# A change to a kernel

A Trainium2 kernel in raw Bass. Each change is traced through the code before it is run; then its result is given, and at the end why.

## The inputs

From the reference program:

~~~python
D_MODEL = 1024
BATCH = 1
SEQ = 512
DEPTH = 1
MLSTM_HEADS = 4
MLSTM_HEAD_DIM = D_MODEL // 8
MLSTM_WIDTH = MLSTM_HEADS * MLSTM_HEAD_DIM
HGRN_HEADS = 4
HGRN_HEAD_DIM = D_MODEL // 8
HGRN_WIDTH = HGRN_HEADS * HGRN_HEAD_DIM
MIX_WIDTH = MLSTM_WIDTH + HGRN_WIDTH
CONV_WIDTH = 4
MLSTM_CHUNK = 64
HGRN_CHUNK = 16
D_FF = ((8 * D_MODEL // 3 + 255) // 256) * 256
FFN_RESIDUAL_WEIGHT = 0.5
EPS = 1e-6
N_MOD = 9
M_NEG = -1e30
PROJ_SPLITS = [MLSTM_WIDTH, MLSTM_WIDTH, MLSTM_WIDTH, MLSTM_WIDTH, 2 * MLSTM_HEADS,
               HGRN_WIDTH, HGRN_WIDTH, HGRN_WIDTH, HGRN_WIDTH]
PROJ_WIDTH = sum(PROJ_SPLITS)
PROJ_IDX = list(np.cumsum(PROJ_SPLITS)[:-1])
DEPTH_2 = 2
N_MIXERS = 2
D_FF_2 = 4 * D_MODEL
NORM_EPS = 1e-6
GLA_HEADS = 4
GLA_DK = D_MODEL // 2 // GLA_HEADS
GLA_DV = D_MODEL // GLA_HEADS
GLA_GATE_RANK = 16
GLA_TAU = 16.0
GLA_CHUNK = 64
GLA_IN = 2 * GLA_HEADS * GLA_DK + 2 * D_MODEL + GLA_GATE_RANK
DIFF_HEADS = 8
DIFF_DV = 2 * DIFF_DH
Q_BLOCK = 128
def setup_inputs(seed=0):
    out = dict(first_inputs(seed))
    for name, value in second_inputs(seed + 1).items():
        if name != "x":
            out[name + "_2"] = value
    return out
def setup_inputs(seed=0):
    import zlib
    import numpy as np
    out = dict(_drawn_inputs(seed))
    spreads = {}
    factors = {'ffn1_pre_g': 4.922,
     'ffn1_post_g': 6.568,
     'mix_pre_g': 2.886,
     'mix_post_g': 3.35,
     'mlstm_conv_b': 64.0,
     'mlstm_norm_g': 20.392,
     'hgrn_lb_logits': 2.69,
     'hgrn_norm_g': 4.793,
     'ffn2_pre_g': 5.425,
     'ffn2_post_g': 7.495,
     'gla_b_a_2': 4.99,
     'gla_b_r_2': 8.0,
     'gla_norm_g_2': 5.782,
     'diff_lambda_2': 2.817,
     'diff_subln_g_2': 6.263}
    for name, (base, spread) in spreads.items():
        noise = np.random.default_rng([zlib.crc32(name.encode()), seed]).standard_normal(out[name].shape)
        drawn = base * np.exp(spread * noise) if base else spread * noise
        out[name] = __import__('jax').numpy.asarray(drawn.astype(out[name].dtype))
    for name, factor in factors.items():
        out[name] = (out[name] * factor).astype(out[name].dtype)
    return out
~~~

## The kernel

This version passes the check below. Parts that the changes do not touch are left out, as marked.

~~~python
import math
from collections import deque
from contextlib import ExitStack
import numpy as np
import concourse.bass as bass
from concourse import mybir
S = 512
D = 1024
NT = D // 128
EPS = 1e-6
NRAW = 6
NW = 4
NTMP = 8
FFN_GROUPS = (8, 6, 8)
HALVED = {"gla": 3, "mlp0": 3, "diff": 3, "mlp1": 2}
# ... lines 16 to 45 left out
    at, out = 0, {}
# ... lines 47 to 50 left out
def constants():
# ... lines 52 to 70 left out
    for n, h in enumerate(LEVELS):
# ... lines 72 to 76 left out
        self.make, self.sem, self.count, self.at, self.emptied = make, {}, {}, {}, {}
# ... lines 78 to 91 left out
    def on(self, kind, *key):
        if self.rehearsal:
            return None, 1
        return self.sem[kind], self.at[kind, key]
class Banks:
# ... lines 97 to 99 left out
    def begin(self):
        self.turn, self.before = deque(range(len(self.tiles))), {}
    def take(self, key, hold):
        b = self.turn.popleft()
        if not hold:
            self.turn.append(b)
        before, self.before[b], self.of[key] = self.before.get(b), key, b
        return self.tiles[b], before
    def let_go(self, key):
        self.turn.append(self.of[key])
    def at(self, *key):
        return self.tiles[self.of.get(key, 0)]
    def next(self):
        b = self.turn[0]
        return self.tiles[b], self.before.get(b)
# ... lines 115 to 117 left out
    def wait_ge(self, sem, value):
        if sem is None:
            return
        if self.seen.get(sem.name, 0) < value:
            self.seen[sem.name] = value
            self.engine.wait_ge(sem, value)
class Rehearsal:
    def matmul(self, *operands, **settings):
        return self
# ... lines 127 to 136 left out
def half_of(ap, t):
    return ap[:, 256 * t:256 * t + 256] if len(ap.shape) == 2 else ap[:, 2 * t:2 * t + 2, :]
def d4(ap):
    return ap.rearrange("p (j t) -> p j t", j=4)
def plan(k, dram):
    lin, ada, marks = [], {}, {}
    def add_units(name, tag, i0, i1, width=1024):
        for i in range(i0, i1):
            lin.append((name, i, tag, width))
            marks[tag] = len(lin)
    def add(name, tag, width=1024):
        add_units(name, tag, 0, dram[name].shape[0], width)
    for b, n in (("ffn1", 3), ("mix", 0), ("ffn2", 3)):
        if b == "mix":
            for part in MIX_ORDER:
                add_units("w_" + part[0], part[0], part[1], part[2], 256 if part[0] == "mif" else 1024)
# ... lines 153 to 158 left out
    for layer in range(2):
        if layer == 0:
            for part in ("gq", "ga", "gk", "gv", "gr", "go"):
# ... lines 162 to 168 stand in the diff
            if g:
                add(f"{b}_dn{g - 1}", f"{b}_dn{g - 1}")
        add(f"{b}_dn3", f"{b}_dn3")
    stream = []
    for vs, start, end in ADA_PLAN:
        todo = [(v, n) for v in vs for n in range(8)]
        a, b = marks[start] if start else 0, marks[end]
        for n, x in enumerate(todo):
            ada.setdefault(a + n * (b - a) // len(todo), []).append(x)
    ada[3] = [x for n in range(4) for x in ada.pop(n, [])]
    for n, u in enumerate(lin):
# ... lines 180 to 185 stand in the diff
            u = what
        elif what[1] == 7:
            k.complete.setdefault(u + 1, []).append(what[0])
class Engine:
    def __init__(self, k, e):
        self.k, self.e, self.w, self.sig, self.u, self.ahead = k, e, Once(e), k.sig, 0, deque()
# ... lines 192 to 195 left out
class Pe(Engine):
    def bank(self, *key, hold=False):
        tile, before = self.k.banks.take(key, hold)
        if before is not None and not self.sig.rehearsal:
            self.w.wait_ge(*self.sig.on(self.sig.emptied[before][0], *self.sig.emptied[before][1]))
        return tile
    def linear(self, tag, x, order=range(8), kts=None):
        w, sig, e, k = self.w, self.sig, self.e, self.k
        xh, xl, lo, st = x
        u = self.count(tag)
        out = self.bank("u", u)
        w.wait_ge(*sig.on("wlo", u))
        order = list(order if kts is None else range(kts))
        for kt in order:
            w.wait_ge(*sig.on(lo, *st, kt))
            self.three(out, u, kt, xh[:, kt, :], xl[:, kt, :], kt == order[0], kt == order[-1])
# ... lines 212 to 219 stand in the diff
        if last:
            mm.then_inc(*self.sig.up(kind, u))
    def quadrants(self, tag, st):
# ... lines 223 to 225 left out
        slot, times = k.slot("lin", u)
        w.wait_ge(k.s_raw[slot], 16 * times)
        for kt in range(NT):
            q = kt % 4
            w.wait_ge(*self.sig.on("yfull", st, kt))
            mm = self.e.matmul(out[32 * q:32 * q + 32, :], k.raw[:, slot, 32 * kt:32 * kt + 32], k.tm(kt)[:, 0:S],
                               start=kt < 4, stop=kt >= 4)
        mm.then_inc(*self.sig.up("lin", u))
    def last_units(self, st, tag, x, ready, many):
        w, sig = self.w, self.sig
        us = [self.count(tag) for _ in range(many)]
        for t in range(2):
            for i, u in enumerate(us):
                out = half_of(self.bank("u" if t else "half", u), t)
                w.wait_ge(*sig.on("wlo", u))
                for kt in range(NT):
# ... lines 242 to 245 left out
                    xh, xl = x(kt)
                    w.wait_ge(*sig.on(*ready, kt))
                    self.three(out, u, kt, half_of(xh, t), half_of(xl, t), kt == 0, kt == 7, "lin" if t else "half")
    def first_units(self, tags, x, hi, before):
        w, sig, e, k = self.w, self.sig, self.e, self.k
        xh, xl, lo, st = x
        us = [self.count(tag) for tag in tags]
        outs = {u: self.bank("u", u) for u in us[0:2]}
        def high(kt, u, t):
# ... lines 255 to 266 stand in the diff
        for t in range(2):
            for kt in range(NT):
                if (t, kt) == (0, 3):
                    self.half_totals(before, 1)
                if (t, kt) == (0, 6):
                    self.half_spread(before, 1)
# ... lines 273 to 278 left out
            if t == 0:
                outs[us[2]] = self.bank("u", us[2])
# ... lines 281 to 284 left out
        k, w, sig = self.k, self.w, self.sig
# ... lines 286 to 299 left out
    def pair(self, tags, x, hi, order=range(8), hook=None):
        w, sig, e, k = self.w, self.sig, self.e, self.k
        xh, xl, lo, st = x
        us = [self.count(tag) for tag in tags]
        outs = [self.bank("u", u) for u in us]
        order = list(order)
        for kt in order:
            if hook:
                hook(kt)
            w.wait_ge(*sig.on(hi, *st, kt))
# ... lines 310 to 321 stand in the diff
        w, sig, e, k = self.w, self.sig, self.e, self.k
        xh, xl, lo, st = x
        outs = [self.bank("t", self.u, j) for j in range(4)]
        for kp in range(4):
            u = self.count(tag)
            w.wait_ge(*sig.on("wlo", u))
            for j in range(4):
                for k2 in range(2):
# ... lines 330 to 336 stand in the diff
                if kp == 3 and j < 3:
                    mm.then_inc(*sig.up("tok", u - 3, j))
            mm.then_inc(*sig.up("lin", u))
    def four(self, tags, x, hi, early, lag, between=None):
        w, sig, e, k = self.w, self.sig, self.e, self.k
        xh, xl, lo, st = x
        us = [self.count(tag) for tag in tags]
        outs = [self.bank("u", u) for u in us]
        def high(kt, group):
            w.wait_ge(*sig.on(hi, *st, kt))
            c = slice(128 * kt, 128 * kt + 128)
# ... lines 348 to 358 stand in the diff
        groups = (us[0:early], us[early:])
        for n in range(NT + lag):
            for kt, group in zip((n, n - lag), groups):
# ... lines 362 to 379 left out
        w, sig, k = self.w, self.sig, self.k
# ... lines 381 to 385 left out
        for kt in range(8):
# ... lines 387 to 389 left out
    def warm(self, n):
        out, before = self.k.banks.next()
        self.w.wait_ge(self.k.s_cst, 16)
        if before is not None and not self.sig.rehearsal:
            self.w.wait_ge(*self.sig.on(self.sig.emptied[before][0], *self.sig.emptied[before][1]))
        for _ in range(n):
            self.e.matmul(out, self.k.ones, self.k.cst[:, 0:S], start=True, stop=True)
    def column(self, out, col, sq, first, last, js=range(4)):
        for j in js:
            mm = self.e.matmul(out[:, col + j:col + j + 1], sq[:, 128 * j:128 * j + 128], self.k.one,
                               start=first and j == js[0], stop=last and j == js[-1])
        return mm
    def rows(self, key, tiles):
        k = self.k
        out = self.bank("rows", *key)
        for q, t in enumerate(tiles):
# ... lines 406 to 418 left out
    def bridge(self, st):
        w, sig, k = self.w, self.sig, self.k
        out, two = self.bank("S", st), self.bank("S2", st)
# ... lines 422 to 424 left out
        self.column(two, 0, k.tm(0), True, False)
# ... lines 426 to 428 left out
        self.column(two, 0, k.tm(1), False, False)
        w.wait_ge(*sig.on("czsum", st))
        self.column(two, 4, k.tm(6), False, True).then_inc(*sig.up("tot", "two", st))
# ... lines 432 to 434 left out
        self.warm(1)
# ... lines 436 to 442 left out
    def root(self, st, warm=2):
        if warm:
            self.warm(warm)
        self.w.wait_ge(*self.sig.on("rrow", st))
        self.spread(("R", st), self.k.rs, 0)
        if warm:
            self.warm(warm)
    def ffn(self, st, counts, gated):
        k = self.k
        y = (k.yhi, k.ylo, "ylo", (st,))
        def up(g):
            tag, n = f"{st}_up{g}", counts[g] * (2 if gated else 1)
            done = 0
            if g == 0:
                done = 4 if gated else 3
# ... lines 458 to 467 left out
        def down(g):
            a = (k.ahi[st][g % 2], k.alo[st][g % 2], "alo", (st, g))
            last = not gated and g == len(counts) - 1
# ... lines 471 to 485 left out
        w, sig, e, k = self.w, self.sig, self.e, self.k
# ... lines 487 to 515 left out
        w, sig, e, k = self.w, self.sig, self.e, self.k
# ... lines 517 to 520 left out
        at = 0
# ... lines 522 to 529 left out
    def mix(self):
        w, sig, e, k = self.w, self.sig, self.e, self.k
# ... lines 532 to 636 left out
        x = (k.yhi, k.ylo, "ylo", ("mixx",))
        order = [4, 5, 6, 7, 0, 1, 2, 3]
        self.pair(["wout", "wout"], x, "yhi", order, lambda kt: mlstm_spreads() if kt == 0 else None)
        for _ in range(6):
            self.linear("wout", x, order)
        self.bridge("mix")
    def gla(self):
        w, sig, e, k = self.w, self.sig, self.e, self.k
        y = (k.yhi, k.ylo, "ylo", ("gla",))
# ... lines 646 to 691 left out
        x = (k.yhi, k.ylo, "ylo", ("glax",))
        self.pair(["go", "go"], x, "yhi", hook=second)
        for _ in range(6 - HALVED["gla"]):
            self.linear("go", x)
        self.last_units("gla", "go", lambda kt: (k.yhi[:, kt, :], k.ylo[:, kt, :]), ("ylo", "glax"), HALVED["gla"])
    def diff(self):
        w, sig, e, k = self.w, self.sig, self.e, self.k
        y = (k.yhi, k.ylo, "ylo", ("diff",))
        self.first_units(["dqkv"] * 3, y, "yhi", "mlp0")
        self.linear("dqkv", y)
# ... lines 702 to 716 stand in the diff
                return
            h = n // 3
            out = self.bank("vt", h)
            w.wait_ge(*sig.on("vcopy", h))
            for j in range(4):
                c = slice(128 * j, 128 * j + 128)
                mm = e.transpose(out[:, c], k.tm(7)[:, c], k.ident)
            mm.then_inc(*sig.up("vt", h))
        for n, kt in k.d_before[0:4]:
            part(n, kt)
        turn(2)
        for n, kt in k.d_before[4:]:
            part(n, kt)
        def softmaxes(s, h, i):
            wd = 128 * (i + 1)
            outs = [self.bank("ds", s, c) for c in range(2)]
            w.wait_ge(*sig.on("rope", 2 * h))
            w.wait_ge(*sig.on("rope", 2 * h + 1))
            for c in range(2):
                rows = slice(64 * c, 64 * c + 64)
                e.matmul(outs[c][:, 0:wd], k.dq[rows, h, 128 * i:128 * i + 128], k.dk[rows, h, 0:wd],
                         start=True, stop=True).then_inc(*sig.up("dscore", s, c))
        def turned(s, h, i):
            out = self.bank("dt", s)
            w.wait_ge(*sig.on("dcomb", s))
            for j in range(i + 1):
                c = slice(128 * j, 128 * j + 128)
                mm = e.transpose(out[:, c], k.dp[:, s % 3, 0, c], k.ident)
            mm.then_inc(*sig.up("dturn", s))
        def values(s, h, i):
            out = self.bank("do", h, hold=True) if i == 0 else k.banks.at("do", h)
# ... lines 748 to 753 left out
            if i == 3:
                k.banks.let_go(("do", h))
# ... lines 756 to 767 left out
        for s in range(34):
            if s < 32:
                softmaxes(s, *divmod(s, 4))
            now = k.d_parts[s]
            cut = len(now) // 2
            for n, kt in now[:cut]:
                part(n, kt)
# ... lines 775 to 778 left out
            for n, kt in now[cut:]:
                part(n, kt)
# ... lines 781 to 788 left out
        for n, kt in k.d_parts[34]:
            part(n, kt)
        norm_columns(7)
# ... lines 792 to 804 stand in the diff
        self.w.wait_ge(k.s_cst, 16)
        self.row_of_c()
        self.warm(3)
        self.totals("start")
        self.root("start", 0)
        self.warm(2)
# ... lines 811 to 816 left out
        self.diff()
# ... lines 818 to 820 left out
class Act(Engine):
# ... lines 822 to 824 left out
    def prep_to(self, u):
        k, w = self.k, self.w
        while self.ready <= min(u, len(k.lin) - 1):
            n = self.ready
            if k.lin[n][2] in QUADRANTS:
                self.ready += 1
                continue
# ... lines 832 to 840 stand in the diff
        u = self.ahead.popleft() if self.ahead else self.count(tag)
        self.prep_to(u + NW - 1)
        return u
    def four(self, tags):
        self.ahead.extend([self.count(tag) for tag in tags])
        self.prep_to(self.ahead[0] + NW)
    def pair(self, tags, hook=None):
        us = [self.count(tag) for tag in tags]
        self.prep_to(us[0] + NW - 1)
        if hook:
            hook()
        self.prep_to(us[0] + NW)
        return us
    def tokens(self, tag, kind, first, dst):
        us = [self.count(tag) for _ in range(4)]
        self.prep_to(us[0] + NW + 1)
        for j in range(4):
            self.w.wait_ge(*(self.sig.on("tok", us[0], j) if j < 3 else self.sig.on("lin", us[3])))
            self.e.activation(dst(j), self.k.banks.at("t", us[0], j), self.k.ACT.Copy).then_inc(
                *self.sig.up(kind, first[0], first[1] + j, bank=("t", us[0], j)))
        self.prep_to(us[0] + NW + 2)
# ... lines 862 to 870 left out
    def last_units(self, st, g, tag, nx=None, v_shift=None):
        k, w, sig, e = self.k, self.w, self.sig, self.e
        first = NT - HALVED[st]
        us = [self.count(tag) for _ in range(first, NT)]
        self.prep_to(us[-1])
        def squared(n, t):
            w.wait_ge(*sig.on("acc", st, g, n, t))
            w.wait_ge(*sig.on("sqadd", st, n - 3, *((t,) if n - 3 >= first else ())))
            self.square("sq", (st, n, t), half_of(k.tm(5 + (n - 1) % 3)[:, 0:S], t), half_of(k.h[:, n, :], t))
        def root(t):
            c = slice(2 * t, 2 * t + 2)
# ... lines 882 to 884 left out
        def high(n, t):
            w.wait_ge(*sig.on("scaled", nx, n, t))
            w.wait_ge(*sig.on("mod", v_shift))
            e.activation(half_of(k.yhi[:, n, :], t), half_of(k.tm(n)[:, 0:S], t), k.ACT.Identity,
# ... lines 889 to 891 left out
        if nx:
            self.prep_to(us[-1] + 1)
        for n in range(first, NT):
            squared(n, 0)
        root(0)
        if nx is None:
            for n in range(first, NT):
# ... lines 899 to 902 left out
        self.prep_to(us[-1] + 2)
# ... lines 904 to 906 left out
        self.prep_to(us[-1] + 3)
# ... lines 908 to 914 left out
        self.prep_to(us[-1] + 4)
# ... lines 916 to 918 left out
        k, w, sig = self.k, self.w, self.sig
# ... lines 920 to 942 left out
    def prenorm(self, st, sums, v_shift):
        k, w, sig = self.k, self.w, self.sig
        def whole(n):
            w.wait_ge(*sig.on("ylo", st, n))
# ... lines 947 to 964 left out
        k, w, sig = self.k, self.w, self.sig
# ... lines 966 to 972 left out
    def ffn(self, st, counts, gated):
        k, w, sig, e = self.k, self.w, self.sig, self.e
        fn = k.ACT.Silu if gated else k.ACT.Relu
        before = []
        def up(g):
            for i in range(counts[g]):
                tag, first = f"{st}_up{g}", (g, i) == (0, 0)
# ... lines 980 to 984 left out
                if len(before) >= 4:
                    w.wait_ge(*sig.on("alo", *before[-4]))
# ... lines 987 to 991 left out
                if g >= 2 and i == 0:
                    w.wait_ge(*sig.on("lin", k.last[f"{st}_dn{g - 2}"]))
                e.activation(k.ahi[st][g % 2][:, i, :], buf, k.ACT.Copy).then_inc(*sig.up("ahi", st, g, i))
        def down(g):
            for n in range(NT - HALVED[st] if not gated and g == 3 else NT):
# ... lines 997 to 1001 left out
                if g == len(counts) - 1:
                    if n == NT - 1:
                        self.prep_to(self.u + NW - 2)
                    w.wait_ge(*sig.on("acc", st, g, n))
# ... lines 1006 to 1020 left out
        k, w, sig, e = self.k, self.w, self.sig, self.e
# ... lines 1022 to 1036 left out
    def mix(self):
        k, w, sig, e, F = self.k, self.w, self.sig, self.e, self.k.ACT
# ... lines 1039 to 1123 left out
        def gate(unit=self.unit):
# ... lines 1125 to 1153 left out
        w.wait_ge(*sig.on("lin", k.last["mo"]))
# ... lines 1155 to 1163 left out
        us = self.pair(["wout", "wout"], mlstm_normed)
# ... lines 1165 to 1172 left out
    def gla(self):
        k, w, sig, e, F = self.k, self.w, self.sig, self.e, self.k.ACT
# ... lines 1175 to 1223 left out
        def heads_normed(a, b):
            w.wait_ge(*sig.on("lin", k.last["gr"]))
# ... lines 1226 to 1240 left out
        us = self.pair(["go", "go"], lambda: heads_normed(4, 8))
        for n in range(NT - HALVED["gla"]):
            if n >= 2:
                self.unit("go")
            w.wait_ge(*sig.on("acc", "gla", 0, n))
            self.square_end("gla", n)
    def diff(self):
        k, w, sig, e, F = self.k, self.w, self.sig, self.e, self.k.ACT
# ... lines 1249 to 1281 left out
        for n, kt in k.d_before:
# ... lines 1283 to 1288 left out
        def head(h):
            w.wait_ge(*sig.on("dval", 4 * h + 3))
            e.activation(k.dq[:, h, :], k.banks.at("do", h), F.Copy).then_inc(*sig.up("ho", "d", h, bank=("do", h)))
# ... lines 1292 to 1295 left out
        for s in range(34):
# ... lines 1297 to 1310 left out
            if 1 <= s < 33:
                wd = 128 * ((s - 1) % 4 + 1)
                w.wait_ge(*sig.on("dturn", s - 1))
                if s >= 3:
                    w.wait_ge(*sig.on("dval", s - 3))
                e.activation(k.daT[:, (s - 1) % 2, 0:wd], k.banks.at("dt", s - 1)[:, 0:wd], F.Copy).then_inc(
# ... lines 1317 to 1324 stand in the diff
                row_root(0)
            if s == 26:
                row_root(1)
            if s == 31:
                row_root(2)
            if s >= 5 and s % 4 == 1:
                head(s // 4 - 1)
# ... lines 1332 to 1339 stand in the diff
        for n in range(0, NT, 2):
            e.dma_start(k.h[:, n, :], k.dram["x"][:, n, :]).then_inc(k.s_tile[n], 16)
        w.wait_ge(k.s_par, 16)
# ... lines 1343 to 1362 left out
        self.last_units("mlp0", 3, "mlp0_dn3", "diff", 15)
        self.diff()
        self.last_units("diff", 0, "do", "mlp1", 18)
        self.ffn("mlp1", [8] * 4, False)
        self.last_units("mlp1", 3, "mlp1_dn3")
class Dve(Engine):
# ... lines 1369 to 1371 left out
    def prep_to(self, u):
        k, w, sig, e, ALU = self.k, self.w, self.sig, self.e, self.k.ALU
        place = k.place["lin", min(u, len(k.lin) - 1)]
        while self.pos <= place:
            n = self.pos
            self.pos += 1
            kind, what = k.stream[n]
            raw = k.raw[:, n % NRAW, :]
            if kind == "lin":
                for v in k.complete.get(what - 4, []):
                    self.need(v)
                if k.lin[what][2] in QUADRANTS:
# ... lines 1384 to 1390 stand in the diff
    def ada(self, v, n):
        k, w, sig = self.k, self.w, self.sig
        at = 8 * v + n
        if v < 2:
            raw = k.first_ada[v][n]
            w.wait_ge(k.s_first[n], 32)
        else:
            slot, times = k.slot("ada", (v, n))
            raw = k.raw[:, slot, :]
            w.wait_ge(k.s_raw[slot], 16 * times)
        w.wait_ge(*sig.on("crow", 1 if v < 9 else 2))
        self.e.scalar_tensor_tensor(raw, raw, 1.0, k.crow[:, :], k.ALU.mult, k.ALU.mult,
# ... lines 1403 to 1413 left out
    def unit(self, tag):
        u = self.ahead.popleft() if self.ahead else self.count(tag)
        self.prep_to(u + NW - 1)
        return u
    def four(self, tags):
        self.ahead.extend([self.count(tag) for tag in tags])
        self.prep_to(self.ahead[0] + NW)
    def pair(self, tags, hook=None):
        us = [self.count(tag) for tag in tags]
        self.prep_to(us[0] + NW - 1)
        if hook:
            hook()
        self.prep_to(us[0] + NW)
        return us
    def tokens(self, tag):
        us = [self.count(tag) for _ in range(4)]
        self.prep_to(us[0] + NW + 2)
# ... lines 1431 to 1437 left out
    def last_units(self, st, g, tag, v_gate, nx=None, pre=None, v_shift=None, v_scale=None):
        k, w, sig, e, ALU = self.k, self.w, self.sig, self.e, self.k.ALU
        A = k.coef[:, 0:8]
        first = NT - HALVED[st]
        us = [self.count(tag) for _ in range(first, NT)]
        self.prep_to(us[-1])
        def added(n, t):
            if g:
                w.wait_ge(*sig.on("acc", st, g - 1, n))
            self.gated(st, g, n, us[n - first], v_gate, t)
# ... lines 1448 to 1451 left out
        def scaled(n, t):
# ... lines 1453 to 1455 left out
            e.scalar_tensor_tensor(half_of(k.tm(n)[:, 0:S], t), half_of(k.h[:, n, :], t),
                                   A[:, n:n + 1] if nx else k.pc("final_g_2", n), half_of(k.banks.at("R", st, t), t), ALU.mult,
# ... lines 1458 to 1460 left out
        def low(n, t):
            key = (nx, n) if t else (nx, n, 0)
            w.wait_ge(*sig.on("yhi", *key))
            e.scalar_tensor_tensor(half_of(k.ylo[:, n, :], t), half_of(k.tm(n)[:, 0:S], t),
                                   k.mod[:, 8 * v_shift + n:8 * v_shift + n + 1], half_of(k.f(k.yhi[:, n, :]), t),
                                   ALU.add, ALU.subtract).then_inc(*sig.up("ylo", *key))
        for n in range(first, NT - 1):
# ... lines 1468 to 1486 left out
        self.prep_to(us[-1] + 1)
# ... lines 1488 to 1513 left out
    def first_norm(self, g):
        k, w, sig, e, ALU = self.k, self.w, self.sig, self.e, self.k.ALU
        A, one = k.coef[:, 0:8], k.coef[:, 8:16]
        w.wait_ge(k.s_par, 16)
        e.tensor_scalar(one, k.pc("ada_b", 8, 8), 1.0, None, ALU.add).then_inc(*sig.up("bias1"))
# ... lines 1519 to 1528 left out
        def low(n):
            w.wait_ge(*sig.on("yhi", "ffn1", n))
            e.scalar_tensor_tensor(k.ylo[:, n, :], k.tm(n)[:, 0:S], k.mod[:, n:n + 1], k.f(k.yhi[:, n, :]), ALU.add,
                                   ALU.subtract).then_inc(*sig.up("ylo", "ffn1", n))
# ... lines 1533 to 1564 left out
    def add(self, st, n, buf):
        k, w, sig = self.k, self.w, self.sig
        if n > 1:
            w.wait_ge(*sig.on("dsum", st, n - 1))
        self.e.tensor_tensor(k.tm(0)[:, 0:S], k.tm(0)[:, 0:S], buf, k.ALU.add).then_inc(*sig.up("dsum", st, n))
    def bridge_product(self, st, n, z):
        k, w, sig, e = self.k, self.w, self.sig, self.e
# ... lines 1572 to 1583 left out
    def bridge(self, st, nx, z, g, v_shift, v_scale):
        k, w, sig, e, ALU = self.k, self.w, self.sig, self.e, self.k.ALU
        A, C = k.coef[:, 0:8], k.coef[:, 8:16]
        r, total, t, two = k.rs[:, 0:4], k.rs[:, 8:12], k.rs[:, 12:16], k.banks.at("S2", st)
# ... lines 1588 to 1593 left out
        w.wait_ge(*sig.on("tot", "two", st))
        w.wait_ge(*sig.on("rrow", st))
        e.tensor_tensor(t, two[:, 4:8], r, ALU.mult).then_inc(*sig.up("ssum", "step", st, 0))
        w.wait_ge(*sig.on("ssum", "step", st, 0))
        e.scalar_tensor_tensor(t, two[:, 0:4], 2.0, t, ALU.mult, ALU.add).then_inc(
# ... lines 1599 to 1615 left out
        def low(n):
            w.wait_ge(*sig.on("yhi", nx, n))
            e.scalar_tensor_tensor(k.ylo[:, n, :], k.tm(n)[:, 0:S], k.mod[:, 8 * v_shift + n:8 * v_shift + n + 1],
                                   k.f(k.yhi[:, n, :]), ALU.add, ALU.subtract).then_inc(*sig.up("ylo", nx, n))
# ... lines 1620 to 1639 left out
    def gated(self, st, g, n, u, v_gate, t=None):
        k, w = self.k, self.w
        self.need(v_gate)
        w.wait_ge(*self.sig.on("mod", v_gate))
        w.wait_ge(*self.sig.on("half" if t == 0 else "lin", u))
        h, y = k.h[:, n, :], k.banks.at("half" if t == 0 else "u", u)
        if t is not None:
            h, y = half_of(h, t), half_of(y, t)
        self.e.scalar_tensor_tensor(h, y, k.mod[:, 8 * v_gate + n:8 * v_gate + n + 1], h, k.ALU.mult, k.ALU.add).then_inc(
            *self.sig.up("acc", st, g, n, *(() if t is None else (t,)), bank=("half" if t == 0 else "u", u)))
    def ffn(self, st, counts, gated, v_gate, post_g=None):
        k, w, sig, e, ALU = self.k, self.w, self.sig, self.e, self.k.ALU
        at = 0
        def up(g):
            nonlocal at
            for i in range(counts[g]):
                tag, first = f"{st}_up{g}", (g, i) == (0, 0)
# ... lines 1657 to 1665 left out
                e.tensor_tensor(buf, buf, k.banks.at("u", u) if gated else buf, ALU.mult).then_inc(
# ... lines 1667 to 1670 left out
        def down(g):
            for n in range(NT - HALVED[st] if not gated and g == 3 else NT):
                u = self.unit(f"{st}_dn{g}")
                if not gated:
                    if g:
                        w.wait_ge(*sig.on("acc", st, g - 1, n))
                    self.gated(st, g, n, u, v_gate)
                elif g:
                    if g == 1:
                        w.wait_ge(*sig.on("yac", st, n))
                    else:
                        w.wait_ge(*sig.on("acc", st, g - 1, n))
# ... lines 1683 to 1688 left out
                    if g == 2:
                        w.wait_ge(*sig.on("acc", st, g, n))
# ... lines 1691 to 1698 left out
    def to_y(self, st, n, src):
        self.w.wait_ge(*self.sig.on("yhi", st, n))
        hi, lo = self.k.x_in(st, n)
        self.e.tensor_tensor(lo, d4(src) if len(hi.shape) == 3 else src, self.k.f(hi),
                             self.k.ALU.subtract).then_inc(*self.sig.up("ylo", st, n))
    def decay(self, st, q, kk, fd, forget, bg):
        k, w, sig, e, ALU = self.k, self.w, self.sig, self.e, self.k.ALU
# ... lines 1706 to 1741 left out
        k, w, sig, e, ALU = self.k, self.w, self.sig, self.e, self.k.ALU
# ... lines 1743 to 1838 left out
        def gate(unit=self.unit):
# ... lines 1840 to 1888 left out
        us = self.pair(["wout", "wout"], mlstm_normed)
# ... lines 1890 to 1897 left out
    def gla(self):
        k, w, sig, e, ALU = self.k, self.w, self.sig, self.e, self.k.ALU
# ... lines 1900 to 1905 left out
        e.memset(chunks, 1.0).then_inc(*sig.up("gls", "one", 0))
        w.wait_ge(*sig.on("gls", "one", 0))
        e.memset(chunks.rearrange("p (n t) -> p n t", t=64)[:, :, 0:1], 0.0).then_inc(*sig.up("gls", "one", 1))
        z, l = [k.tm(2 + i)[:, 0:S] for i in range(4)], [k.gf[:, i, :] for i in range(4)]
        gks = [self.unit("gk"), self.unit("gk")]
        for i in range(4):
# ... lines 1912 to 1914 left out
            w.wait_ge(*sig.on("gls", "one", 1))
# ... lines 1916 to 1965 left out
        us = self.pair(["go", "go"], second)
        for n in range(NT - HALVED["gla"]):
            self.gated("gla", 0, n, us[n] if n < 2 else self.unit("go"), 11)
    def diff(self):
        k, w, sig, e, ALU = self.k, self.w, self.sig, self.e, self.k.ALU
# ... lines 1971 to 1980 left out
        for n, part in enumerate((PI_A, PI_B, PI_C)):
            w.wait_ge(*sig.on("dang", 3 + n))
            e.scalar_tensor_tensor(ang, kf, -part, ang, ALU.mult, ALU.add).then_inc(*sig.up("dang", 4 + n))
# ... lines 1984 to 2017 left out
        for n, kt in k.d_before:
            if kt == 7:
                self.unit("dqkv")
        def variance(g):
            first = sum(k.dsizes[:g])
            last, n = first + k.dsizes[g] - 1, 4 * k.dsizes[g]
            sums = k.dsum[:, 4 * first:4 * first + n]
            w.wait_ge(*sig.on("dcm", 4 * last + 3, 1))
            e.scalar_tensor_tensor(sums, sums, EPS, sums, ALU.mult, ALU.mult).then_inc(*sig.up("deps", g))
            w.wait_ge(*sig.on("deps", g))
            w.wait_ge(*sig.on("hcol", "d", last))
# ... lines 2029 to 2037 left out
        for s in range(34):
# ... lines 2039 to 2054 left out
            if s < 32:
# ... lines 2056 to 2061 left out
                                       ALU.mult).then_inc(*sig.up("dcm", s, 1))
                w.wait_ge(*sig.on("dcm", s, 1))
                e.scalar_tensor_tensor(p[:, 0, 0:wd], p[:, 1, 0:wd], m[:, 7:8], p[:, 0, 0:wd], ALU.mult,
# ... lines 2065 to 2074 stand in the diff
                self.to_y("diffx", hh, k.dq[:, hh, :])
        variance(3)
        row_root(3)
# ... lines 2078 to 2084 stand in the diff
        self.ffn("ffn1", FFN_GROUPS, True, 2, pc("ffn1_post_g", 0, 8))
        self.bridge("ffn1", "mix", lambda n: k.yac["ffn1"][:, n, :], pc("mix_pre_g", 0, 8), 3, 4)
        self.mix()
# ... lines 2088 to 2093 left out
        self.last_units("mlp0", 3, "mlp0_dn3", 14, "diff", pc("norm_g_2", 16, 8), 15, 16)
        self.diff()
        self.last_units("diff", 0, "do", 17, "mlp1", pc("norm_g_2", 24, 8), 18, 19)
        self.ffn("mlp1", [8] * 4, False, 20)
        self.last_units("mlp1", 3, "mlp1_dn3", 20)
class Pool(Engine):
    def squares(self, st):
        k, w, sig, ALU = self.k, self.w, self.sig, self.k.ALU
        total = k.tm(4)[:, 0:S]
        first = NT - HALVED[st]
        w.wait_ge(*sig.on("sq", st, 0))
        for n in range(1, first):
# ... lines 2106 to 2110 left out
        for t in range(2):
            for n in range(first, 7):
                w.wait_ge(*sig.on("sq", st, n, t))
                w.wait_ge(*sig.on("sqadd", st, n - 1, *((t,) if n > first else ())))
                self.e.tensor_tensor(half_of(total, t), half_of(total, t), half_of(k.tm(5 + (n - 1) % 3)[:, 0:S], t),
                                     ALU.add).then_inc(*sig.up("sqadd", st, n, t))
    def bridge(self, st):
        k, w, sig, ALU = self.k, self.w, self.sig, self.k.ALU
        for n in range(1, 7):
            for kind, total in (("sq", 4), ("cz", 6)):
                w.wait_ge(*sig.on(kind, st, n))
                w.wait_ge(*(sig.on(kind + "add", st, n - 1) if n > 1 else sig.on(kind, st, 0)))
                acc = k.tm(total)[:, 0:S]
                self.e.tensor_tensor(acc, acc, k.tm(total + 1)[:, 0:S], ALU.add).then_inc(*sig.up(kind + "add", st, n))
# ... lines 2125 to 2127 left out
    def decay(self, st, kk, fd, forget, kin):
        k, w, sig = self.k, self.w, self.sig
        end = 63 if st == "gla" else 0
        for h in range(4 if st == "gla" else 0):
            kv = kk[:, h, :].rearrange("p (b i) -> p b i", i=64)
            last = fd[:, h, :].rearrange("p (b i) -> p b i", i=64)[:, :, 63]
            w.wait_ge(*sig.on("score", st, h, -1))
            w.wait_ge(*sig.on(forget, h))
            self.e.tensor_tensor(kv, kv, bc(last, 64, 2), k.ALU.mult).then_inc(*sig.up("kdec", st, h, -1))
        for n, hh in enumerate(k.levels[st][:-1]):
# ... lines 2138 to 2149 left out
    def program(self):
        k, w, sig, e, ALU = self.k, self.w, self.sig, self.e, self.k.ALU
# ... lines 2152 to 2165 left out
        w.wait_ge(*sig.on("ylo", "gla", 0))
# ... lines 2167 to 2182 left out
        self.squares("diff")
        self.squares("mlp1")
class Sp(Engine):
    def program(self):
        k, w, sig, e = self.k, self.w, self.sig, self.e
# ... lines 2188 to 2191 left out
        for n in range(NT):
# ... lines 2193 to 2195 left out
            for u in ((0,), (1,), (), (2,), (3,), (), (), ())[n]:
                e.dma_start(k.raw[:, u, :], k.dram["ffn1_up0"][u]).then_inc(k.s_raw[u], 16)
        for n, (kind, what) in enumerate(k.stream):
            slot = n % NRAW
            if n < 4:
                continue
            if n >= NRAW:
                kind0, what0 = k.stream[n - NRAW]
                if kind0 == "lin":
                    w.wait_ge(*sig.on("lin" if k.lin[what0][2] in QUADRANTS else "wlo", what0))
                else:
                    w.wait_ge(*sig.on("ada", *what0))
            if kind == "ada":
                v, i = what
                src = k.dram["ada"][v, i] if v < 9 else k.dram["ada_2"][v - 9, i]
                e.dma_start(k.raw[:, slot, :], src).then_inc(k.s_raw[slot], 16)
                continue
            name, i, tag, width = k.lin[what]
            e.dma_start(k.raw[:, slot, 0:width], k.dram[name][i]).then_inc(k.s_raw[slot], 16)
            if what == 4:
                e.dma_start(k.msk[:, :, :].rearrange("p n t -> p (n t)"), k.dram["msk"]).then_inc(k.s_msk, 16)
            if what == k.first["dqkv"] + NW - 1:
                w.wait_ge(*sig.on("ylo", "diff", 0))
                e.dma_start(k.tm(0)[:, 0:S].bitcast(k.i32), k.dram["pos"]).then_inc(k.s_pos, 16)
        for t in range(2):
            for n in range(NT):
                w.wait_ge(*sig.on("final", n, t))
                e.dma_start(half_of(k.out[n], t), half_of(k.tm(n)[:, 0:S], t)).then_inc(k.s_tile[n], 16)
        for n in range(NT):
            w.wait_ge(k.s_tile[n], 48)
def build_program(nc, dram, out):
# ... lines 2227 to 2232 left out
    with ExitStack() as ctx:
# ... lines 2234 to 2239 left out
        k.ylo = sb("ylo", [128, NT, S], f32r)
        k.raw = sb("raw", [128, NRAW, 1024])
        k.whi = sb("whi", [128, NW, 1024], f32r)
        k.wlo = sb("wlo", [128, NW, 1024], f32r)
# ... lines 2244 to 2266 left out
        with ExitStack() as s:
            first = sb("first", [128, 2, NT, 1024], fp32, s)
            k.first_ada = [[first[:, v, n, :] for n in range(NT)] for v in range(2)]
# ... lines 2270 to 2316 left out
        k.sig = Signals(sem)
        k.ident = k.cst[:, IDENT:IDENT + 128]
        k.ones = k.cst[:, ONES:ONES + 128]
        k.one = k.cst[:, ONES:ONES + 1]
# ... lines 2321 to 2323 left out
        k.dgroups = [(g, n, n == size - 1) for g, size in enumerate(k.dsizes) for n in range(size)]
        six = [(d4(dxh[:, h, :]), dxl[:, :, 128 * h:128 * h + 128]) for h in range(6)]
        k.x_in = lambda st, kt: six[kt] if st == "diffx" and kt < 6 else (k.yhi[:, kt, :], k.ylo[:, kt, :])
# ... lines 2327 to 2336 stand in the diff
        k.levels = {"mix": ALL_LEVELS, "gla": GLA_LEVELS}
        k.row_scale = {"h": 1 / 128, "g": 1 / 256, "d": 1 / 128}
        plan(k, dram)
        k.place = {x: n for n, x in enumerate(k.stream)}
        k.slot = lambda kind, what: (k.place[kind, what] % NRAW, k.place[kind, what] // NRAW + 1)
        tags = [x[2] for x in k.lin]
        k.first = {t: tags.index(t) for t in tags}
        k.last = {t: len(tags) - 1 - tags[::-1].index(t) for t in tags}
        for part in (Pe, Act, Dve, Pool, Sp):
            part(k, Rehearsal()).program()
# ... lines 2347 to 2372 left out
def lay_out(x):
# ... lines 2374 to 2396 left out
    for b in ("ffn1", "ffn2"):
        gate, up, down = (x[f"{b}_w_{p}"][0] for p in ("gate", "up", "down"))
        for g in range(3):
            c = slice(128 * sum(FFN_GROUPS[:g]), 128 * sum(FFN_GROUPS[:g + 1]))
# ... lines 2401 to 2417 left out
    d["w_gr"] = by_feature(w[:, 2048:3072])
    d["w_ga"] = by_quadrant(np.concatenate([w[:, 3072:3088], w[:, 0:16]], 1))
    d["w_go"] = by_feature(x["gla_w_o_2"][0])
# ... lines 2421 to 2426 stand in the diff
            c = slice(1024 * g, 1024 * g + 1024)
            d[f"mlp{layer}_up{g}"] = by_feature(w1[:, c])
# ... lines 2429 to 2443 left out
~~~

## The check

Each version is built for the chip and then run in the instruction-level simulator with its race detector on. The run must end, and the outputs must be finite and agree with the reference within bounds. A version can fail by a data race, a semaphore race, a deadlock, NaN or inf, wrong values, a read of memory that it has not written, or a refusal by the build. The simulator fills memory that was never written with NaN and refuses most reads of bytes that still belong to an earlier tile.

## Change 1, to the kernel above

~~~diff
--- before.py
+++ after.py
@@ -162,7 +162,9 @@
                 add("w_" + part, part, 256 if part == "ga" else 1024)
         else:
             add("w_dqkv", "dqkv")
-            add("w_do", "do")
+            add("w_do0", "do0", 512)
+            add("w_do1", "do1", 512)
+            add_units("w_do", "do", NT - HALVED["diff"], NT)
         b = f"mlp{layer}"
         for g in range(4):
             add(f"{b}_up{g}", f"{b}_up{g}")
@@ -180,6 +182,17 @@
         stream.append(("lin", n))
         stream += [("ada", x) for x in ada.get(n, [])]
     k.lin, k.stream = lin, stream
+    k.home, k.before, at = [], [], 0
+    holds = {}
+    for u, (name, i, tag, width) in enumerate(lin):
+        halves = (0,) if tag in ("do0", "do1") else (0, 1)
+        at += at % 2 * (len(halves) - 1)
+        k.home.append((at // 2 % NW, 512 * (at % 2)))
+        spots = [(at + i) % (2 * NW) for i in halves]
+        k.before.append(sorted({holds[x] for x in spots if x in holds}))
+        for x in spots:
+            holds[x] = u
+        at += len(halves)
     k.complete, u = {}, -1
     for kind, what in stream:
         if kind == "lin":
@@ -212,8 +225,9 @@
         return u
     def three(self, out, u, kt, xh, xl, first, last, kind="lin"):
         e, k = self.e, self.k
-        c = slice(128 * kt, 128 * kt + 128)
-        wh, wl = k.whi[:, u % NW, c], k.wlo[:, u % NW, c]
+        slot, at = k.home[u]
+        c = slice(at + 128 * kt, at + 128 * kt + 128)
+        wh, wl = k.whi[:, slot, c], k.wlo[:, slot, c]
         e.matmul(out, wh, xh, start=first, stop=False)
         e.matmul(out, wh, xl, start=False, stop=False)
         mm = e.matmul(out, wl, xh, start=False, stop=last)
@@ -255,12 +269,12 @@
             c, key = slice(128 * kt, 128 * kt + 128), (*st, kt) if t else (*st, kt, 0)
             w.wait_ge(*sig.on(hi, *key))
             w.wait_ge(*sig.on("wlo", u))
-            e.matmul(half_of(outs[u], t), k.whi[:, u % NW, c], half_of(xh[:, kt, :], t), start=kt == 0, stop=False)
-            e.matmul(half_of(outs[u], t), k.wlo[:, u % NW, c], half_of(xh[:, kt, :], t), start=False, stop=False)
+            e.matmul(half_of(outs[u], t), k.whi[:, k.home[u][0], c], half_of(xh[:, kt, :], t), start=kt == 0, stop=False)
+            e.matmul(half_of(outs[u], t), k.wlo[:, k.home[u][0], c], half_of(xh[:, kt, :], t), start=False, stop=False)
         def low(kt, u, t):
             key = (*st, kt) if t else (*st, kt, 0)
             w.wait_ge(*sig.on(lo, *key))
-            mm = e.matmul(half_of(outs[u], t), k.whi[:, u % NW, 128 * kt:128 * kt + 128], half_of(xl[:, kt, :], t),
+            mm = e.matmul(half_of(outs[u], t), k.whi[:, k.home[u][0], 128 * kt:128 * kt + 128], half_of(xl[:, kt, :], t),
                           start=False, stop=kt == NT - 1)
             if t and kt == NT - 1:
                 mm.then_inc(*sig.up("lin", u))
@@ -310,12 +324,12 @@
             for u, out in zip(us, outs):
                 w.wait_ge(*sig.on("wlo", u))
                 c = slice(128 * kt, 128 * kt + 128)
-                e.matmul(out, k.whi[:, u % NW, c], xh[:, kt, :], start=kt == order[0], stop=False)
-                e.matmul(out, k.wlo[:, u % NW, c], xh[:, kt, :], start=False, stop=False)
+                e.matmul(out, k.whi[:, k.home[u][0], c], xh[:, kt, :], start=kt == order[0], stop=False)
+                e.matmul(out, k.wlo[:, k.home[u][0], c], xh[:, kt, :], start=False, stop=False)
         for u, out in zip(us, outs):
             for kt in order:
                 w.wait_ge(*sig.on(lo, *st, kt))
-                mm = e.matmul(out, k.whi[:, u % NW, 128 * kt:128 * kt + 128], xl[:, kt, :], start=False,
+                mm = e.matmul(out, k.whi[:, k.home[u][0], 128 * kt:128 * kt + 128], xl[:, kt, :], start=False,
                               stop=kt == order[-1])
             mm.then_inc(*sig.up("lin", u))
     def tokens(self, tag, x):
@@ -330,7 +344,7 @@
                     kt = 2 * kp + k2
                     w.wait_ge(*sig.on(lo, *st, kt))
                     c, t = slice(512 * k2, 512 * k2 + 512), slice(128 * j, 128 * j + 128)
-                    wh, wl = k.whi[:, u % NW, c], k.wlo[:, u % NW, c]
+                    wh, wl = k.whi[:, k.home[u][0], c], k.wlo[:, k.home[u][0], c]
                     e.matmul(outs[j], xh[:, kt, t], wh, start=kt == 0, stop=False)
                     e.matmul(outs[j], xl[:, kt, t], wh, start=False, stop=False)
                     mm = e.matmul(outs[j], xh[:, kt, t], wl, start=False, stop=kt == 7)
@@ -348,11 +362,11 @@
             for u in group:
                 w.wait_ge(*sig.on("wlo", u))
                 out = outs[u - us[0]]
-                e.matmul(out, k.whi[:, u % NW, c], xh[:, kt, :], start=kt == 0, stop=False)
-                e.matmul(out, k.wlo[:, u % NW, c], xh[:, kt, :], start=False, stop=False)
+                e.matmul(out, k.whi[:, k.home[u][0], c], xh[:, kt, :], start=kt == 0, stop=False)
+                e.matmul(out, k.wlo[:, k.home[u][0], c], xh[:, kt, :], start=False, stop=False)
         def low(kt, u):
             w.wait_ge(*sig.on(lo, *st, kt))
-            mm = e.matmul(outs[u - us[0]], k.whi[:, u % NW, 128 * kt:128 * kt + 128], xl[:, kt, :], start=False,
+            mm = e.matmul(outs[u - us[0]], k.whi[:, k.home[u][0], 128 * kt:128 * kt + 128], xl[:, kt, :], start=False,
                           stop=kt == NT - 1)
             if kt == NT - 1:
                 mm.then_inc(*sig.up("lin", u))
@@ -702,15 +716,15 @@
         first = self.u - 4
         outs = {}
         def part(n, kt):
-            u = first + n
-            st = "diff" if n < 24 else "diffx"
-            xh, xl = k.x_in(st, kt)
+            u, last = first + n, 7 if n < 24 else 3
+            st, at = ("diff", kt) if n < 24 else ("diffx", kt if n < 29 else kt + 4)
+            xh, xl = k.x_in(st, at)
             if kt == 0:
                 outs[u] = self.bank("u", u, hold=True)
             w.wait_ge(*sig.on("wlo", u))
-            w.wait_ge(*sig.on("ylo", st, kt))
-            self.three(outs[u], u, kt, xh, xl, kt == 0, kt == 7)
-            if kt == 7:
+            w.wait_ge(*sig.on("ylo", st, at))
+            self.three(outs[u], u, kt, xh, xl, kt == 0, kt == last)
+            if kt == last:
                 k.banks.let_go(("u", u))
         def turn(n):
             if n % 3 < 2:
@@ -792,13 +806,11 @@
         for n, kt in k.d_parts[35]:
             part(n, kt)
         spread(7)
-        self.warm(2)
-        for n in range(24, 28):
-            part(n, 7)
-        for n in range(28, 32 - HALVED["diff"]):
-            for kt in range(8):
-                part(n, kt)
-        self.u = first + 32 - HALVED["diff"]
+        for n, kt in k.d_parts[36]:
+            part(n, kt)
+        for n in range(29, 34):
+            part(n, 3)
+        self.u = first + 34
         self.last_units("diff", "do", lambda kt: k.x_in("diffx", kt), ("ylo", "diffx"), HALVED["diff"])
     def program(self):
         k = self.k
@@ -832,9 +844,10 @@
             width = k.lin[n][3]
             slot, times = k.slot("lin", n)
             w.wait_ge(k.s_raw[slot], 16 * times)
-            if n >= NW:
-                w.wait_ge(*self.sig.on("lin", n - NW))
-            self.e.activation(k.whi[:, n % NW, 0:width], k.raw[:, slot, 0:width],
+            for u in k.before[n]:
+                w.wait_ge(*self.sig.on("lin", u))
+            home, at = k.home[n]
+            self.e.activation(k.whi[:, home, at:at + width], k.raw[:, slot, 0:width],
                               k.ACT.Copy).then_inc(*self.sig.up("whi", n))
             self.ready += 1
     def unit(self, tag):
@@ -1317,8 +1330,10 @@
                     *sig.up("daT", s - 1, bank=("dt", s - 1)))
             for n in k.d_done[s]:
                 copied(n, self.unit("dqkv"))
-            if s == 30:
-                self.prep_to(k.first["do"] + 3)
+            for n in k.d_out[s]:
+                self.unit("do0")
+            if s == 33:
+                self.prep_to(k.last["do1"])
             for hh in k.d_normed.get(s, ()):
                 self.to_y("diffx", hh, k.dq[:, hh, :], "hn", "d", hh)
             if s == 18:
@@ -1332,8 +1347,8 @@
         row_root(3)
         self.to_y("diffx", 7, k.dq[:, 7, :], "hn", "d", 7)
         for n in range(NT - HALVED["diff"]):
-            self.unit("do")
-            w.wait_ge(*sig.on("acc", "diff", 0, n))
+            self.unit("do1")
+            w.wait_ge(*sig.on("acc", "diff", 1, n))
             self.square_end("diff", n)
     def program(self):
         k, w, sig, e = self.k, self.w, self.sig, self.e
@@ -1384,7 +1399,8 @@
                     continue
                 width = k.lin[what][3]
                 w.wait_ge(*sig.on("whi", what))
-                e.tensor_tensor(k.wlo[:, what % NW, 0:width], raw[:, 0:width], k.f(k.whi[:, what % NW, 0:width]),
+                home, at = k.home[what]
+                e.tensor_tensor(k.wlo[:, home, at:at + width], raw[:, 0:width], k.f(k.whi[:, home, at:at + width]),
                                 ALU.subtract).then_inc(*sig.up("wlo", what))
             else:
                 self.ada(*what)
@@ -2065,10 +2081,12 @@
                                        ALU.add).then_inc(*sig.up("dcomb", s))
             for n in k.d_done[s]:
                 self.unit("dqkv")
+            for n in k.d_out[s]:
+                self.gated("diff", 0, n, self.unit("do0"), 17)
             if s in (18, 26, 30):
                 variance((18, 26, 30).index(s))
-            if s == 30:
-                self.prep_to(k.first["do"] + 3)
+            if s == 33:
+                self.prep_to(k.last["do1"])
             for hh in k.d_spread.get(s, ()):
                 normed(hh)
             for hh in k.d_normed.get(s, ()):
@@ -2078,7 +2096,8 @@
         normed(7)
         self.to_y("diffx", 7, k.dq[:, 7, :])
         for n in range(NT - HALVED["diff"]):
-            self.gated("diff", 0, n, self.unit("do"), 17)
+            w.wait_ge(*sig.on("acc", "diff", 0, n))
+            self.gated("diff", 1, n, self.unit("do1"), 17)
     def program(self):
         k, w, sig, e, pc = self.k, self.w, self.sig, self.e, self.k.pc
         self.first_norm(pc("ffn1_pre_g", 0, 8))
@@ -2327,10 +2346,12 @@
         slices = [(n, kt) for n in range(4, 24) for kt in range(8)]
         k.d_before = slices[:12]
         k.d_parts = [slices[12 + 140 * i // 26:12 + 140 * (i + 1) // 26] for i in range(26)]
-        one, two = ([(n + i, kt) for kt in range(7) for i in range(2)] for n in (24, 26))
-        k.d_parts += [slices[152 + 2 * i:154 + 2 * i] + one[i:i + 1] for i in range(4)]
-        k.d_parts += [one[4:8], one[8:12], two[0:4], two[4:8], two[8:10], two[10:12] + one[12:] + two[12:]]
+        k.d_parts += [slices[152:156], slices[156:160]]
+        k.d_parts += [[(n, kt) for kt in range(4)] for n in range(24, 29)]
+        k.d_parts += [[(n, kt) for n in (a, a + 1) for kt in range(2)] for a in (29, 31)]
+        k.d_parts += [[(n, 2) for n in range(29, 33)], [(33, kt) for kt in range(3)]]
         k.d_done = {i: [n for n, kt in part if kt == 7] for i, part in enumerate(k.d_parts)}
+        k.d_out = {i: [n - 24 for n, kt in part if n > 23 and kt == 3] for i, part in enumerate(k.d_parts)}
         k.d_done[-1] = [4]
         k.d_spread = {20: (0,), 21: (1,), 22: (2,), 23: (3,), 27: (4,), 28: (5,), 32: (6,)}
         k.d_normed = {24: (0, 1), 25: (2, 3), 29: (4,), 30: (5,), 33: (6,)}
@@ -2421,6 +2442,7 @@
     w = x["diff_w_in_2"][0]
     d["w_dqkv"] = np.stack([by_feature(w[:, 1024 * i:1024 * i + 1024]) for i in range(3)], 1).reshape(24, 128, 1024)
     d["w_do"] = by_feature(x["diff_w_o_2"][0])
+    d["w_do0"], d["w_do1"] = (d["w_do"][0:NT - HALVED["diff"], :, 512 * i:512 * i + 512] for i in range(2))
     for layer in range(2):
         w1, w2 = x["mlp_w1_2"][layer], x["mlp_w2_2"][layer]
         for g in range(4):
~~~

### Trace

1. The hunks, in order.
   - `plan`: `w_do` becomes five half units `do0`, five half units `do1` (width 512) and three whole `do` units. `k.home` and `k.before` are added.
   - `three`, `first_units`, `pair`, `tokens`, `four`: whi/wlo slot taken from `k.home`.
   - Pe `diff`: `part` ends at kt 3 for n≥24, reads `at` up to 7, and the tail is reordered.
   - Act and Dve prep: address from `home`; Act waits on `k.before`.
   - Act and Dve `diff`: units `do0` and `do1`, and `gated` writes k.h twice (keys `acc diff 0 n`, `acc diff 1 n`).
   - `d_parts`, `d_out`, and `lay_out` arrays `w_do0`, `w_do1`.

2. Unit numbers. Let F be `k.first["dqkv"]`. dqkv is F..F+23, do0 is F+24..28, do1 is F+29..33, do is F+34..36. Pe has counted 4 units, so `first = self.u - 4` = F. `part` uses F+n up to n=33 and `self.u = first + 34` leaves F+34 for `last_units`. Act and Dve count 24, then five at `d_out`, five do1, three do. All agree.

3. Homes. Every unit before F+24 is whole, so `at` = 2u and home is (u%4, 0), as before. Take F%4=0 for the slot numbers.
   - do0: (0,0) (0,512) (1,0) (1,512) (2,0).
   - do1: (2,512) (3,0) (3,512) (0,0) (0,512).
   - Ten halves leave `at` even, so F+34 is (1,0), F+35 (2,0), F+36 (3,0), F+37 (0,0).

   Largest half column: 512+128*3+128 = 1024, the row's end.

4. Do the waits cover the old holders?
   - F+24 and F+25 wait on lin F+20; F+26 and F+27 on F+21; F+28 and F+29 on F+22; F+30 and F+31 on F+23.
   - F+32 waits on F+24, F+33 on F+25.
   - F+34 waits on F+26 and F+27; F+35 on F+28 and F+29; F+36 on F+30 and F+31; F+37 on F+32 and F+33; F+38 on F+34.

   Each covers all bytes being overwritten. Pe waited `wlo` before those matmuls, so Dve's read of whi is behind the lin signal too. Dve writes wlo only after `whi`, which follows the same lin. No race on either buffer.

5. Can prep run too far ahead and hang? `unit(F+24)` preps F+27, needing lin F+21. `prep_to(k.last["do1"])` at s=33 needs lin F+25, which Pe finishes at s=29. do1 units: F+31 preps F+34 (lin F+26, F+27); F+33 preps F+36 (lin F+30, F+31). In `last_units`, us[-1]+1 = F+37 needs F+33 and +2 needs F+34, the same distances as before. No unit's prep waits on itself or on a later unit.

6. The part lists. 26 entries hold slices 12..151; entries 26 and 27 are n=23, kt 0..3 and 4..7. Entries 28..32 are n=24..28 with kt 0..3; 33 is (29,0),(29,1),(30,0),(30,1); 34 is the same for 31 and 32; 35 is kt 2 of 29..32; 36 is (33,0..2). Then `part(n, 3)` closes 29..33. Each half unit gets exactly four slices, with start at 0 and stop at 3. `d_out` is n=0..4 at s=28..32 and empty elsewhere; `d_done` stays dqkv only, since no half unit has kt 7.

7. Are operands normalised in time? n=24 at s=28 reads heads 0..3, written at 24 and 25. Entries 33 and 34 read heads 4 and 5 (29, 30). Entry 35 reads head 6 (33). Entry 36 reads 4..6, and head 7 is first read in the closing loop, guarded by `sig.on("ylo", st, at)`. `x_in("diffx", at)` is given the true head index, and `w_do1` holds columns 512..1023, which are kt 4..7. The product is therefore split correctly.

8. Are weights there for Pe? F+29 and F+30 at s=33: `unit(F+28)` at s=32 prepped through F+31. F+32 and F+33: the s=33 prep, in both Act and Dve. Closed by `w.wait_ge(*sig.on("wlo", u))`.

9. New dependence: Dve's `gated` at s=28..32 blocks on lin F+24+n, which Pe signals inside its own step s. Does Pe need, before that, anything Dve does later in step s? Dve emits `dcomb` s before `gated`. What follows in Dve is `variance(2)` at 30, `normed` at 28 and 32, and `to_y` at 29 and 30. Pe's half-unit operands in these steps do not depend on those. Banks could: a norm-column bank filled by Pe near s=29 is emptied by `variance(2)`. Pe takes two `ds`, one `u`, at most one `dt` bank and, at s=28, one `vt` bank before finishing its part. With the `do` bank held and eight banks, about seven rotate, so a bank taken just earlier is not reached within five takes. Lines 775-788 and the tile list are left out, so that count rests on the usual eight banks.

10. Held banks. Previously units 24..27 were held together while `do` was held as well. Now the hold is two at s=33, four at 34 and 35, and five once 33 starts after `spread(7)`. Three banks of eight still rotate. The three `half` takes pop those, then the `u` takes pop banks of 29.. which `acc diff 1 n` empties; Dve reaches that with no need of the last units.

11. k.h. The second `gated` reads what the first wrote on the same engine, where VectorE read-after-write needs a semaphore, as the Trainium skill says in "VectorE: DVE Perf Modes". The line `w.wait_ge(*sig.on("acc", "diff", 0, n))` supplies it. Act squares after `sig.on("acc", "diff", 1, n)`. `last_units("diff", 0, ...)` uses `acc diff 0 n t` for n=5..7, on both engines, and `if g:` is false, so no key collides. Should hidden `scaled` wait on `acc diff 0 n` for n<5, it also reads R, built from squares taken after `acc diff 1 n`, so the value is ordered.

12. Modulation 17 is needed at s=28. `self.unit("do0")` first preps the stream to F+27, the position at which the old first `gated` also stood. `ADA_PLAN` is left out; if a range ended at marks["do"] the ada items would spread slightly later. Nothing printed shows that.

13. DMA: `raw[:, slot, 0:512]` takes `w_do0[i]` of [128, 512]; Act and Dve touch only 0:512. `add` takes its count of 5 from shape[0], and `add_units` takes w_do rows 5..7. Dram declaration lines are left out. SBUF does not grow.

14. Weighing. No printed line yields a race, a hang or a wrong sum. The riskiest new accesses are the half-slot writes of whi, closed by `for u in k.before[n]`, and the twice-updated k.h, closed by the `acc diff 0 n` wait. The remaining doubt is a hang through bank order or the hidden ada plan. The forecast is a pass.

Verdict before the run: it passes the check (chance of passing: 83 in 100).

### Result

The version deadlocked.

~~~text
DeadlockException: Deadlock detected!
simulate(): machine quiescent with 29 timeline(s) still parked — deadlock:
  core 0 I-12315: parked on SemWait { wait: SyncWait { sync_type: semaphore, id: 131, ant_name: Some("s_lin"), wait_mode: sem_ge_imm, wait_value: Some(86), wait_reg: None }, receive_overhead_ns: 8 }
  core 0 I-15160: parked on SemWait { wait: SyncWait { sync_type: semaphore, id: 152, ant_name: Some("s_whi"), wait_mode: sem_ge_imm, wait_value: Some(87), wait_reg: None }, receive_overhead_ns: 7 }
[cut]
~~~

## Trying a fix

The cut message parks one wait on `s_lin` at 86 and another on `s_whi` at 87. Only Dve's prep waits on `whi`; the `lin` waiter is likely Act. Both counts are far below diff's units. In Act's `prep_to(self, u)`, change 1's line `for u in k.before[n]:` rebinds the parameter that `while self.ready <= min(u, len(k.lin) - 1)` rereads. From unit 4, `k.before[n]` is `[n - 4]`, so after one conversion the test compares n + 1 with n - 4 and stops. Act then converts one unit per call instead of reaching its target. `tokens` makes two calls before waiting on its last units, so the lead is used up: Act waits for `lin`, Pe for `qdec`, Dve for `whi`. The target must survive the loop. Renaming the loop variable keeps every wait; no other printed prep has this slip.

~~~diff
--- before.py
+++ after.py
@@ -845,6 +845,6 @@
             slot, times = k.slot("lin", n)
             w.wait_ge(k.s_raw[slot], 16 * times)
-            for u in k.before[n]:
-                w.wait_ge(*self.sig.on("lin", u))
+            for old in k.before[n]:
+                w.wait_ge(*self.sig.on("lin", old))
             home, at = k.home[n]
             self.e.activation(k.whi[:, home, at:at + width], k.raw[:, slot, 0:width],
~~~

With `u` intact, each call converts up to its target again. For all units before the halves the waits equal the old `n - NW` ones, so the stall in the early units should vanish. The patch adds no wait and no space. The remaining risk lies in diff, which the run had not reached: bank order with more held outputs, `need(17)` at s=28, and the left-out modulation plan. Recounted prep distances there all point to finished units, so a pass is likely. Chance of passing: 85 in 100.

The patched version passed the check.

The run confirms that keeping the bound of `prep_to` cures the deadlock; the patched version was not run on a chip. Every wait and the whole change stay, and nothing is given up. The cause miscounts one thing: `tokens` makes one call, `self.prep_to(us[0] + NW + 1)`, before its waits, and its second call follows them. That the `lin` waiter is Act stays a reading, since the message names no engine. Where the lead ran out is a reading too: Act's calls of `tokens` stand in left-out lines, and the message as printed shows no wait on `qdec`.

## Why change 1 failed

A Python `for` loop binds its variable in the enclosing function, and the `while` test reads the new value. Before the change, `if n >= NW:` with a wait on `n - NW` bound no name, so the target held. The circular waits are in the emitted program, so a chip would be expected to hang too: the Trainium skill's "Debugging Trainium Hangs" lists unsatisfiable semaphore waits as a cause.

The trace in hindsight. Step 5 went wrong: "`unit(F+24)` preps F+27". It took the argument of `prep_to` as reached, and checked only which `lin` values are awaited. Step 4 had computed the contents of `k.before` correctly but never ran the loop that consumes them. Running `prep_to(4)` once by hand shows `u` going from 4 to 0. The signature `def prep_to(self, u):`, the `while` line and the new `for u` are all printed.

Step 8 repeats the error for Act: the `s == 33` call cannot reach `k.last["do1"]` if more than one unit is outstanding, and the claim that `unit(F+28)` prepped through F+31 likewise takes the target as reached. Dve's version is sound, since it fixes `place` before its loop and the change binds no `u` there. Step 14's "No printed line yields" a hang is therefore false, and its leftover doubt looked at bank order and the ada plan instead.

The address arithmetic, slice lists and `acc` waits of steps 3, 6 and 11 are not contradicted. The patched version keeps them.

To carry over. When a change adds a loop or an assignment to a function, check that the name it binds is not one that the function still reads, the condition of an enclosing `while` included. Run two trips of the outer loop before trusting how far it goes.
